# A change to a kernel

A Trainium2 kernel in raw Bass. Each change is traced through the code before it is run; then its result is given, and at the end why.

## The inputs

From the reference program:

~~~python
D_MODEL = 1024
BATCH = 1
SEQ = 256
DEPTH = 1
CHUNK = 64
Q_BLOCK = 128
A_HEADS = 8
A_HEAD_DIM = D_MODEL // 16
A_WIDTH = A_HEADS * A_HEAD_DIM
POOL_WINDOWS = (2, 4, 8, 16)
POOL_GROUPS = len(POOL_WINDOWS)
POOL_WIDTH = D_MODEL // 4
POOL_GROUP_DIM = POOL_WIDTH // POOL_GROUPS
CONV_WIDTH = D_MODEL // 4
CONV_K = 3
N_BRANCH = 3
MIX_WIDTH = A_WIDTH + POOL_WIDTH + CONV_WIDTH
D_FF = 4 * D_MODEL
RMS_EPS = 1e-6
NEG_INF = -1e30
IN_COLS = 3 * A_WIDTH + A_HEADS + POOL_WIDTH + 3 * CONV_WIDTH + N_BRANCH * D_MODEL
MIX_WIDTH_2 = D_MODEL
HEAD_DIM = 64
A_WIDTH_2 = D_MODEL // 4
B_WIDTH = D_MODEL // 2
C_WIDTH = D_MODEL // 4
A_HEADS_2 = A_WIDTH_2 // HEAD_DIM
B_HEADS = B_WIDTH // HEAD_DIM
C_GROUPS = C_WIDTH // HEAD_DIM
IN_COLS_2 = 2 * A_WIDTH_2 + 3 * B_WIDTH + 2 * C_WIDTH
CHUNK_2 = 128
MOBA_BLOCK = 256
MOBA_TOPK = 3
Q_BLK = 64
CONV_WIDTH_2 = 31
MEM_LEN = 256
X_HEADS = 4
X_HEAD_DIM = D_MODEL // X_HEADS
D_FF_2 = 4 * D_MODEL
EPS = 1e-6
def setup_inputs(seed=0):
    out = dict(first_inputs(seed))
    for name, value in second_inputs(seed + 1).items():
        if name != "x":
            out[name + "_2"] = value
    return out
def setup_inputs(seed=0):
    import zlib
    import numpy as np
    out = dict(_drawn_inputs(seed))
    spreads = {}
    factors = {'g_mix_post': 2.904,
     'g_ff_pre': 2.889,
     'g_ff_post': 3.222,
     'b_f': 64.0,
     'pool_scale': 2.904,
     'gate_ln_g_2': 14.076,
     'gate_ln_b_2': 35.165,
     'b_s_2': 25.903,
     'b_dw_2': 3.026,
     'conv_gn_b_2': 20.365,
     'conv_gn_g_2': 4.137,
     'post_ffn_g_2': 2.732}
    for name, (base, spread) in spreads.items():
        noise = np.random.default_rng([zlib.crc32(name.encode()), seed]).standard_normal(out[name].shape)
        drawn = base * np.exp(spread * noise) if base else spread * noise
        out[name] = __import__('jax').numpy.asarray(drawn.astype(out[name].dtype))
    for name, factor in factors.items():
        out[name] = (out[name] * factor).astype(out[name].dtype)
    return out
~~~

## The kernel

This version passes the check below. Parts that the changes do not touch are left out, as marked.

~~~python
from contextlib import ExitStack
import numpy as np
import concourse.bass as bass
import concourse.mybir as mybir
from concourse.alu_op_type import AluOpType as ALU
F32 = mybir.dt.float32
F32R = mybir.dt.float32r
ACT = mybir.ActivationFunctionType
AX = mybir.AxisListType
P = 128
D = 1024
S = 256
NT = S // P
KD = D // P
UK = 2
UN = 512
RING = 4
NEG = -1e30
EPS = 1e-6
NH, DH = 8, 64
# ... lines 21 to 43 left out
ATT1_AT = (5, 10, 15, 21)
# ... lines 45 to 51 left out
def unit_sources(t):
# ... lines 53 to 65 left out
    columns = (0, UN, 2 * UN, 3 * NH * DH + NH)
    units += [unit(w_in, j * UK * P, columns[i]) for j in range(RING) for i in FIRST_SLABS]
    for s in range(1, 8):
        units += slab(w_in, 3 * NH * DH + NH + s * UN)
# ... lines 70 to 108 left out
class Turn:
    NAMES = ("norm_squares", "norm_rstd", "normed", "turned", "turned_hi", "turned_lo")
    def __init__(self, shared, scaled_first):
# ... lines 112 to 116 left out
        self.lo = shared.stage("turned_lo", KD // 2)
# ... lines 118 to 136 left out
class Signals:
    def __init__(self, new):
# ... lines 139 to 156 left out
        self.xm, self.ff1t, self.mem, self.in2t = (Turn(turns, True) for _ in range(4))
# ... lines 158 to 164 left out
        self.att1, self.att2, self.cross = Attention(attentions), Attention(attentions), Attention(attentions)
# ... lines 166 to 169 left out
        self.fl_ps, self.fl_out, self.fl_neg, self.fl_ln, self.nlogf = (
            new("fl_ps"), new("fl_out"), new("fl_neg"), new("fl_ln"), new("nlogf"))
# ... lines 172 to 177 left out
        self.ff_shift_ps, self.ff_shift = new("ff_shift_ps"), new("ff_shift")
# ... lines 179 to 196 left out
class Memory:
    def __init__(self, nc, ctx):
# ... lines 199 to 202 left out
        self.lo = sb("lo_ring", [RING, UK, UN], F32R)
# ... lines 204 to 208 left out
        self.h_f32 = sb("h_f32", [KD, S])
# ... lines 210 to 218 left out
        self.v_tok = sb("v_tok", [NT, NH * DH])
# ... lines 220 to 237 left out
        self.w_fl = sb("w_fl", [KD, NH])
        self.fl = sb("forget_logits", [NT, NH])
        self.logf = sb("log_f", [NT, NH])
        self.nlogf8 = sb("minus_8_log_f", [NT, 2, NH])
        self.key_sums = sb("cum_by_keys", [S], F32R)
        self.low_rows = sb("minus_one_in_low_rows", [1])
        self.pick = sb("head_picker", [NH], F32R)
        self.cum8 = sb("cum_log_f_8", [NT, NH])
        self.bf_row = sb("b_f_row", [NH])
# ... lines 247 to 251 left out
        self.bank = [ctx.enter_context(nc.psum_tensor(f"bank{b}", [P, UN], F32)) for b in range(8)]
# ... lines 253 to 269 left out
        self.hid = self.h_f32[:, 0:4]
# ... lines 271 to 276 left out
        self.soft1 = [soft] * 4
# ... lines 278 to 304 left out
def parts():
    return [(e, tt, c0, c1) for e in range(2) for tt, (c0, c1) in enumerate(CUTS)]
def sp_program(nc, t, out, m, s):
# ... lines 308 to 313 left out
    def load_ada(a):
# ... lines 315 to 318 left out
        for i, src in enumerate(ada_source(t, a)):
            sp.dma_start(dst[:, :, i * S:i * S + S] if a < ADA_FIRST else dst.rearrange("p k n -> p (k n)"),
                         src).then_inc(s.ada_in[slot], DMA)
    for tt in range(NT):
# ... lines 323 to 341 left out
    for tt in range(NT):
# ... lines 343 to 345 left out
def act_program(nc, t, m, s):
    act = nc.scalar
    own = Own(act, s.act_own)
    bank, cols, stat, mix, gates = m.bank, m.cols, m.stat, m.mix, m.gates
# ... lines 350 to 371 left out
    def affine_hi(turn, gain, shift, pairs=range(KD // 2), src=m.chunk_ps):
        for b in pairs:
            act.wait_ge(*turn.turned.at(b + 1))
            act.activation(m.h_f32[:, 2 * b, :], src(2 * b), ACT.Identity, bias=shift[:, 2 * b:2 * b + 1],
                           scale=gain[:, 2 * b:2 * b + 1])
            own.then(act.activation(m.h_f32[:, 2 * b + 1, :], src(2 * b + 1), ACT.Identity,
                                    bias=shift[:, 2 * b + 1:2 * b + 2], scale=gain[:, 2 * b + 1:2 * b + 2]))
            act.copy(pair(m.h_hi, 2 * b), pair(m.h_f32, 2 * b)).then_inc(turn.hi.sem, 1)
# ... lines 380 to 394 left out
        for tt in range(NT):
# ... lines 396 to 402 left out
        for e, tt, c0, c1 in parts():
# ... lines 404 to 407 left out
    def normalize(a, g, soft):
        act.wait_ge(*a.recip.at(g + 1))
        _, _, rsum = m.pair_stats(g)
        for e, tt, c0, c1 in parts():
            i = 2 * e + tt
            ins = act.activation(soft[:, e, c0:c1], soft[:, e, c0:c1], ACT.Copy, scale=rsum[:, i:i + 1])
        ins.then_inc(a.prob.sem, 1)
    def take_turned(a, g, b, turned):
        act.wait_ge(*a.turned.at(g + 1))
        act.copy(turned[:, 0, :], bank[b][:, 0:384]).then_inc(a.probT.sem, 1)
    def attended_hi(a, g, b, tile, n=1):
        act.wait_ge(*a.out.at(g + 1))
        act.copy(m.br_hi[:, tile:tile + n].rearrange("p a s -> p (a s)"), bank[b][:, 0:n * S]).then_inc(a.br_hi.sem, 1)
    act.dma_start(cols[:, :], t["columns"]).then_inc(s.cols_in, DMA)
    act.wait_ge(s.cols_in, DMA)
    act.activation(m.silu_c[:, :], cols[:, 0:KD], ACT.Silu).then_inc(s.silu_ok, 1)
    for tt in range(NT):
        act.wait_ge(s.x_in[tt], DMA)
        square_sum(s.xm, tt, m.x)
    for tt in range(NT):
        scale_rows(s.xm, tt, m.x, m.norm)
    for b in (1, 2, 3):
        act.wait_ge(*s.xm.turned.at(b + 1))
        act.copy(pair(m.h_f32, 2 * b), bank[4 + b][:, :]).then_inc(s.x_turned, 1)
    hi(0)
    def affine_quarter(q):
        act.wait_ge(s.mix_cols, 2 * q + 2)
        if q:
            act.wait_ge(s.x_turned, q)
        affine_hi(s.xm, m.adacol[:, 8:16], m.adacol[:, 0:8], (q,), (lambda k: m.h_f32[:, k, :]) if q else m.chunk_ps)
    affine_quarter(0)
    for q in range(RING - 1):
        u = RING * q
        hi(u + 1)
        hi(u + 2)
        if q == 0:
            act.wait_ge(s.used, 1)
            act.copy(m.v_tok[:, 0, :], bank[4][:, :]).then_inc(s.v_part, 1)
        hi(u + 3)
        affine_quarter(q + 1)
        hi(u + 4)
    for u in range(9, 13):
        after(u)
    take_half(14, 0, pair(m.qT, 0), s.q_out)
    after(13)
    take_half(15, 2, pair(m.kT, 0), s.k_out)
    after(14)
    act.wait_ge(s.fl_neg, 1)
    own.then(act.activation(m.tmp16[:, 1, :], m.tmp16[:, 0, :], ACT.Exp))
    act.activation(m.tmp16[:, 0, :], m.tmp16[:, 1, :], ACT.Ln, bias=1.0).then_inc(s.fl_ln, 1)
    take_half(16, 6, pair(mix, 0), s.mixA_out)
    load_row(m.rows[:, 0, :], "b_ada", s.mix_rows_in, 2 * D)
    load_row(m.rowtmp[:, :], "g_mix_post", s.mix_rows_in)
    after(15)
    def attention1(step):
# ... lines 463 to 474 stand in the diff
        after(MIX_B + j)
        attention1(j)
# ... lines 477 to 482 stand in the diff
                    act.wait_ge(s.mixers_br, 2)
                for half in range(2):
                    act.activation(pair(gates, 4 * c + 2 * half), bank[2 * ((c + 1) % 2) + half][:, :],
                                   ACT.Sigmoid).then_inc(s.gates_out, 1)
            after(GATES + i)
            attention1(RING + i)
            if i == 13:
                act.wait_ge(s.mixers_ps, 1)
                act.wait_ge(s.conv_ok, 1)
                act.activation(m.br_hi[:, 4, :], bank[7][:, 0:S], ACT.Copy, scale=cols[:, C_POOL:C_POOL + 1])
                act.activation(m.br_hi[:, 5, :], bank[7][:, S:2 * S], ACT.Copy,
                               scale=cols[:, C_POOL + 1:C_POOL + 2]).then_inc(s.mixers_hi, 1)
                act.copy(m.br_hi[:, 6:8, :], m.conv_y1).then_inc(s.mixers_hi, 1)
        if c == 3:
            act.wait_ge(s.gate_row, 4)
            load_row(m.rows[:, 1, :], "b_ada", s.ff_rows_in, 5 * D)
            load_row(m.rowtmp[:, :], "g_ff_post", s.ff_rows_in)
    for n in range(2):
        for j in range(RING):
            after(BRANCH + RING * n + j)
        for i in range(2):
            act.wait_ge(s.merged_sum, 2 * n + i + 1)
            k = 4 * n + 2 * i
            act.copy(pair(m.h_hi, k), pair(m.h_f32, k)).then_inc(s.merged_hi, 1)
    act.dma_start(m.mem, t["mem_2"][0].rearrange("(a p) d -> p a d", p=P)).then_inc(s.mem_in, DMA)
    for n in range(2):
        for j in range(RING):
            if j == RING - 1:
                post_squares(s.post1, n, OUT_BANKS[n], OUT + RING * n + RING)
            if not (n == 1 and j == RING - 1):
                after(OUT + RING * n + j)
    act.wait_ge(s.ff_cols, 2)
    for tt in range(NT):
        act.wait_ge(*s.post1.x.at(tt + 1))
        square_sum(s.ff1t, tt, m.x)
    affine_hi(s.ff1t, m.adacol[:, 24:32], m.adacol[:, 16:24])
    after(FF1 - 1)
    load_row(m.rows[:, 0, :], "post_mix_g_2", s.post_mix_row_in)
    def turn_memory(step):
        if step == 0:
            act.wait_ge(s.mem_in, DMA)
            for tt in range(NT):
                square_sum(s.mem, tt, m.mem)
                scale_rows(s.mem, tt, m.mem, m.mem)
        if step == 2:
            gain_hi(s.mem, cols[:, G_MEM:G_MEM + KD], m.memT_hi, range(0, 2), m.mem_ps)
        if step == 4:
            gain_hi(s.mem, cols[:, G_MEM:G_MEM + KD], m.memT_hi, range(2, 4), m.mem_ps)
    def feed_forward(f, post, beside=None):
        def take_hidden(j, u_end, b0):
            act.wait_ge(s.used, u_end)
            if j:
                act.wait_ge(*f.made.at(j))
            for i in range(2):
# ... lines 537 to 542 left out
        for i in range(FF_STEPS - 1):
# ... lines 544 to 548 left out
            if beside:
                beside(i)
# ... lines 551 to 558 left out
    for tt in range(NT):
# ... lines 560 to 583 left out
    def follow(step):
        a = s.att2
        if step in (1, 2, 8, 9):
            g = (1, 2, 8, 9).index(step)
            exponentials(a, g, m.soft2[g])
        if step in (2, 3, 9, 10):
            g = (2, 3, 9, 10).index(step)
            normalize(a, g, m.soft2[g])
        if step in (4, 5, 11, 13):
# ... lines 593 to 597 left out
        if step in (13, 15):
# ... lines 599 to 633 left out
    for i, (n, k) in enumerate(OUT2_ORDER):
# ... lines 635 to 639 left out
        for tt in range(NT):
# ... lines 641 to 653 left out
        for tt in range(NT):
# ... lines 655 to 688 left out
    for i, (n, k) in enumerate(XO_ORDER):
# ... lines 690 to 698 left out
def dve_program(nc, m, s):
    dve = nc.vector
    own = Own(dve, s.dve_own)
    bank, cols, stat, mix, gates = m.bank, m.cols, m.stat, m.mix, m.gates
    ada_ops = [0]
    def lo(u):
        if u >= UNITS:
            return
        dve.wait_ge(s.hi_done, u + 1)
        dve.tensor_tensor(m.lo[:, m.slot(u)], m.raw[:, m.slot(u)], as_f32(m.hi[:, m.slot(u)]),
                          ALU.subtract).then_inc(s.lo_done, 1)
    def ada():
# ... lines 711 to 730 left out
        else:
# ... lines 732 to 735 left out
            ins = dve.scalar_tensor_tensor(out=acc, in0=w, scalar=m.silu_c[:, kc:kc + 1], in1=acc, op0=ALU.mult,
                                           op1=ALU.add)
# ... lines 738 to 744 left out
    def after(u):
        lo(u + RING)
# ... lines 747 to 751 left out
    def gain_lo(turn, gain, dst_hi, dst_lo, pairs=range(KD // 2), ps=m.chunk_ps):
        for b in pairs:
# ... lines 754 to 757 left out
            ins.then_inc(turn.lo.sem, 1)
    def affine_lo(turn, pairs=range(KD // 2)):
        for b in pairs:
            dve.wait_ge(*turn.hi.at(b + 1))
            dve.tensor_tensor(pair(m.h_lo, 2 * b), pair(m.h_f32, 2 * b), as_f32(pair(m.h_hi, 2 * b)),
                              ALU.subtract).then_inc(turn.lo.sem, 1)
# ... lines 764 to 766 left out
    def ada_columns(ps_ok, done, b, n, at, b_at, gain=None):
        dve.wait_ge(ps_ok, 8)
        dve.tensor_tensor(m.adacol[:, at:at + n], bank[b][:, 0:n], cols[:, B_ADA + b_at:B_ADA + b_at + n],
                          ALU.add).then_inc(done, 1)
        if gain is not None:
            dve.wait_ge(done, 1)
            last = m.adacol[:, at + n - KD:at + n]
            dve.scalar_tensor_tensor(out=last, in0=last, scalar=1.0, in1=cols[:, gain:gain + KD], op0=ALU.add,
                                     op1=ALU.mult).then_inc(done, 1)
    def ada_row(ps_ok, rows_in, done, dst, b0):
        dve.wait_ge(ps_ok, 1)
        dve.wait_ge(rows_in, 2 * DMA)
        for i in range(2):
            cs = slice(i * UN, i * UN + UN)
            dve.tensor_tensor(dst[:, cs], dst[:, cs], bank[b0 + i][:, :], ALU.add).then_inc(done, 1)
# ... lines 782 to 784 left out
        for tt in range(NT):
# ... lines 786 to 789 left out
    def post_add(post, width):
        dve.wait_ge(*post.scaled.at(2 * NT))
        dve.wait_ge(*post.rstd.at(1))
        for n in range(D // width):
            for tt in range(NT):
                cs = slice(n * width, n * width + width)
                dve.scalar_tensor_tensor(out=m.x[:, tt, cs], in0=m.norm[:, tt, cs], scalar=stat[:, 28 + tt:29 + tt],
                                         in1=m.x[:, tt, cs], op0=ALU.mult, op1=ALU.add).then_inc(post.x.sem, 1)
    def take_scores(a, g, b0, b1, soft, forget):
        dve.wait_ge(*a.scores.at(g + 1))
        mx, negmx, _ = m.pair_stats(g)
        for e, tt, c0, c1 in parts():
            src = bank[b1 if e else b0][:, c0:c1]
            keys = slice(P, S) if tt == 0 else slice(0, S)
            if forget:
                ins = dve.scalar_tensor_tensor(out=soft[:, e, c0:c1], in0=src,
                                               scalar=m.cum8[:, tt, 2 * g + e:2 * g + e + 1], in1=m.mask[:, keys],
                                               op0=ALU.add, op1=ALU.add)
            else:
                slope = 2.0 ** (-8.0 * (2 * g + e + 1) / NH)
                ins = dve.scalar_tensor_tensor(out=soft[:, e, c0:c1], in0=m.dist[:, keys], scalar=8.0 * slope, in1=src,
                                               op0=ALU.mult, op1=ALU.add)
        ins.then_inc(a.logits.sem, 1)
        dve.wait_ge(*a.logits.at(g + 1))
        for e, tt, c0, c1 in parts():
            i = 2 * e + tt
            ins = dve.tensor_reduce(mx[:, i:i + 1], soft[:, e, c0:c1], AX.X, ALU.max)
        own.then(ins)
        dve.tensor_scalar(negmx, mx, -0.125, None, ALU.mult).then_inc(a.max.sem, 1)
    def reciprocals(a, g):
        dve.wait_ge(*a.exp.at(g + 1))
        _, _, rsum = m.pair_stats(g)
        dve.reciprocal(rsum, rsum).then_inc(a.recip.sem, 1)
    def take_turned(a, g, b, turned):
        dve.wait_ge(*a.turned.at(g + 1))
        dve.tensor_copy(turned[:, 1, :], bank[b][:, 0:384]).then_inc(a.probT_odd.sem, 1)
    def attended_lo(a, g, b, tile, n=1):
        dve.wait_ge(*a.br_hi.at(g + 1))
        flat = slice(tile, tile + n)
        dve.tensor_tensor(m.br_lo[:, flat].rearrange("p a s -> p (a s)"), bank[b][:, 0:n * S],
                          as_f32(m.br_hi[:, flat].rearrange("p a s -> p (a s)")), ALU.subtract).then_inc(a.br.sem, 1)
    def split_to_branch(src, tile, n, done):
        ks = slice(tile, tile + n)
        own.then(dve.tensor_copy(m.br_hi[:, ks, :], src))
        dve.tensor_tensor(m.br_lo[:, ks, :], src, as_f32(m.br_hi[:, ks, :]), ALU.subtract).then_inc(done, 1)
    dve.wait_ge(s.cols_in, DMA)
    dve.wait_ge(s.silu_ok, 1)
    def norm_columns(q, b):
        def quarter(buf, at):
            return buf[:, at:at + 16].rearrange("p (a b) -> p a b", b=8)[:, :, 2 * q:2 * q + 2]
        dve.wait_ge(s.mix_cols_ps, q + 1)
        dve.tensor_tensor(quarter(m.adacol, 0), bank[b][:, 0:4].rearrange("p (a b) -> p a b", b=2),
                          quarter(cols, B_ADA), ALU.add).then_inc(s.mix_cols, 1)
        dve.wait_ge(s.mix_cols, 2 * q + 1)
        scale = m.adacol[:, 8 + 2 * q:10 + 2 * q]
        dve.scalar_tensor_tensor(out=scale, in0=scale, scalar=1.0, in1=cols[:, G_MIX + 2 * q:G_MIX + 2 * q + 2],
                                 op0=ALU.add, op1=ALU.mult).then_inc(s.mix_cols, 1)
    def add_values(q):
        dve.wait_ge(s.used, RING * q + 1)
        if q == 1:
            dve.wait_ge(s.v_part, 1)
        else:
            dve.wait_ge(s.v_sum, q - 1)
        v = m.v_tok[:, 0, :]
        dve.tensor_tensor(v, v, bank[4][:, :], ALU.add).then_inc(s.v_sum, 1)
# ... lines 855 to 864 stand in the diff
            ada()
        lo(u + 1)
        for _ in range(UK):
            ada()
        lo(u + 2)
        if q:
            add_values(q)
        for _ in range(UK):
            ada()
        lo(u + 3)
        norm_columns(q + 1, 4)
        if q < RING - 2:
            for _ in range(UK):
                ada()
        affine_lo(s.xm, (q + 1,))
        lo(u + 4)
        if q == 1:
            dve.wait_ge(s.consts_ok, 1)
            dve.wait_ge(s.ident_ok, 1)
            dve.tensor_tensor(m.pick[0:2 * NH, :], m.ident[0:2 * NH, 0:NH], m.ident[0:2 * NH, NH:2 * NH],
                              ALU.add).then_inc(s.pick_ok, 1)
            dve.reciprocal(m.rcount[:, :, 0:16], m.cnt16[:, 0:2, :]).then_inc(s.rcount_ok, 1)
    after(9)
    after(10)
    add_values(3)
    dve.tensor_copy(m.v_tok[:, 1, :], bank[5][:, :]).then_inc(s.v_sum, 1)
    after(11)
    after(12)
    take_half(14, 1, pair(m.qT, 2), s.q_out)
    after(13)
    take_half(15, 3, pair(m.kT, 2), s.k_out)
# ... lines 896 to 902 stand in the diff
    own.then(dve.tensor_scalar(m.tmp16[:, 0, :], flz, -1.0, None, ALU.mult))
    dve.tensor_tensor(m.tmp16[:, 0, :], m.tmp16[:, 0, :], flz, ALU.min).then_inc(s.fl_neg, 1)
    own.then(dve.tensor_scalar(m.tmp16[:, 2, :], flz, 0.0, None, ALU.min))
    after(14)
    take_half(16, 7, pair(mix, 2), s.mixA_out)
    dve.wait_ge(s.fl_ln, 1)
    lf = m.logf[:, :, :].rearrange("p a h -> p (a h)")
    own.then(dve.tensor_tensor(lf, m.tmp16[:, 2, :], m.tmp16[:, 0, :], ALU.subtract))
    for i in range(2):
        dve.tensor_scalar(m.nlogf8[:, :, i, :], m.logf[:, :, :], -8.0, None, ALU.mult).then_inc(s.nlogf, 1)
    after(15)
    def attention1(step):
        if step == 0:
            rows = slice(0, 2 * NH)
            dve.wait_ge(s.cum_ps, 1)
            dve.wait_ge(s.consts_ok, 1)
            dve.tensor_scalar(m.cum8[:, :, :].rearrange("p a h -> p (a h)"), bank[6][:, 0:2 * NH], -1.0, None,
                              ALU.mult).then_inc(s.cum_out, 1)
            own.then(dve.tensor_copy(m.key_round[rows, :], bank[7][rows, 0:S]))
            dve.scalar_tensor_tensor(out=m.key_sums[rows, :], in0=as_f32(m.key_round[rows, :]),
                                     scalar=m.low_rows[rows, :], in1=bank[7][rows, 0:S], op0=ALU.mult,
                                     op1=ALU.add).then_inc(s.key_sums, 1)
            dve.wait_ge(s.cum_out, 1)
            dve.wait_ge(s.mask_ok, 1)
        for g, at in enumerate(ATT1_AT):
            if step == at:
                take_scores(s.att1, g, 4, 5, m.soft1[g], True)
            if step == at + 2:
                reciprocals(s.att1, g)
            if step == at + 4:
                take_turned(s.att1, g, 7, m.turned1[g])
            if step == at + 5:
                attended_lo(s.att1, g, 6, g)
    for j in range(RING):
        if j == RING - 1:
            take_half(MIX_B + RING, 1, pair(mix, 6), s.mixB_out)
        attention1(j)
        after(MIX_B + j)
    for c in range(6):
        for j in range(RING):
# ... lines 943 to 949 stand in the diff
            if i == 13:
                dve.wait_ge(s.mixers_hi, 1)
                for tile in range(2):
                    ins = dve.scalar_tensor_tensor(out=m.br_lo[:, 4 + tile, :], in0=bank[7][:, tile * S:tile * S + S],
                                                   scalar=cols[:, C_POOL + tile:C_POOL + tile + 1],
                                                   in1=as_f32(m.br_hi[:, 4 + tile, :]), op0=ALU.mult, op1=ALU.subtract)
                ins.then_inc(s.mixers_br, 1)
                dve.wait_ge(s.mixers_hi, 2)
                dve.tensor_tensor(m.br_lo[:, 6:8, :], m.conv_y1, as_f32(m.br_hi[:, 6:8, :]),
                                  ALU.subtract).then_inc(s.mixers_br, 1)
    for n in range(2):
        for br, (units, banks) in enumerate(zip(((0, 1), (2,), (3,)), BRANCH_BANKS[n])):
            for j in units:
                u = BRANCH + RING * n + j
                if j == units[-1]:
                    dve.wait_ge(s.used, u + 1)
                    dve.wait_ge(s.gates_out, 12)
                    for i, b in enumerate(banks):
                        g = pair(gates, KD * br + 4 * n + 2 * i)
                        dve.tensor_tensor(g if br else pair(m.h_f32, 4 * n + 2 * i), g, bank[b][:, :],
                                          ALU.mult).then_inc(s.gated, 1)
                    if br == 2:
                        for i in range(2):
                            dve.wait_ge(s.merged_two, 2 * n + i + 1)
                            dve.wait_ge(s.gated, 6 * n + 4 + i + 1)
                            acc = pair(m.h_f32, 4 * n + 2 * i)
                            dve.tensor_tensor(acc, acc, pair(gates, KD * br + 4 * n + 2 * i),
                                              ALU.add).then_inc(s.merged_sum, 1)
                        lo(u + RING)
                        for i in range(2):
                            k = 4 * n + 2 * i
                            dve.wait_ge(s.merged_hi, 2 * n + i + 1)
                            dve.tensor_tensor(pair(m.h_lo, k), pair(m.h_f32, k), as_f32(pair(m.h_hi, k)),
                                              ALU.subtract).then_inc(s.merged_lo, 1)
                        ada_beside(u + RING)
                if br < 2:
                    after(u)
    for n in range(2):
        for j in range(RING):
            if j == RING - 1:
                post_scale(s.post1, n, OUT_BANKS[n], m.rows[:, 0, :])
            if n == 0 and j == 1:
                ada_columns(s.ff_cols_ps, s.ff_cols, 6, 8, 24, 32, G_FF)
            if n == 0 and j == 2:
                ada_row(s.ff_row_ps, s.ff_rows_in, s.ff_row, m.rows[:, 1, :], 4)
            if not (n == 1 and j == RING - 1):
                after(OUT + RING * n + j)
    post_add(s.post1, D)
    for tt in range(NT):
        scale_rows(s.ff1t, tt, m.x)
    affine_lo(s.ff1t)
    after(FF1 - 1)
    def turn_memory(step):
        if step == 2:
            dve.wait_ge(s.ff_row_ps, 1)
# ... lines 1005 to 1007 left out
    def feed_forward(f, post, row, width, beside=None):
# ... lines 1009 to 1029 left out
        for i in range(FF_STEPS - 1):
# ... lines 1031 to 1040 left out
            if beside:
                beside(i)
# ... lines 1043 to 1063 left out
    def conv_taps(n):
        for _ in range(n):
# ... lines 1066 to 1069 left out
            if k == 0:
                dve.wait_ge(s.glu, 1)
                ins = dve.tensor_scalar(m.conv_y2[:, tile, :], m.pad_u[:, tile, 0:S], w,
                                        cols[:, C_BDW + tile:C_BDW + tile + 1], ALU.mult, ALU.add)
            else:
                dve.wait_ge(done, k)
                ins = dve.scalar_tensor_tensor(out=m.conv_y2[:, tile, :], in0=m.pad_u[:, tile, k:k + S], scalar=w,
                                               in1=m.conv_y2[:, tile, :], op0=ALU.mult, op1=ALU.add)
# ... lines 1078 to 1085 left out
        for tt in range(NT):
# ... lines 1087 to 1090 left out
    def gate_scale():
        dve.wait_ge(s.gate_rstd, 1)
        for tt in range(NT):
# ... lines 1094 to 1097 left out
            dve.tensor_tensor(v, v, m.ln_rows[:, 1, :], ALU.add).then_inc(s.v_normed, 1)
            dve.wait_ge(s.v_normed, tt + 1)
    def gate_mix():
        dve.wait_ge(s.gate_mix_ps, 1)
        dve.wait_ge(s.u_ok, 1)
        for tile in range(2):
            for tt in range(NT):
                c = slice(tt * P, tt * P + P)
                ins = dve.tensor_tensor(m.ya[:, tile, c], bank[2][:, tile * S + tt * P:tile * S + tt * P + P],
                                        m.bs_row[:, tile, :], ALU.add)
# ... lines 1108 to 1115 left out
        if step in (4, 5, 11, 13):
            g = (4, 5, 11, 13).index(step)
            take_turned(a, g, pair_bank(g) + 1, m.turned2[g])
        if step in (0, 1, 6, 7):
            g = (0, 1, 6, 7).index(step)
            take_scores(a, g, pair_bank(g), pair_bank(g) + 1, m.soft2[g], False)
        if step in (2, 3, 9, 10):
# ... lines 1123 to 1130 left out
        if step in (13, 15):
# ... lines 1132 to 1167 left out
    for i, (n, k) in enumerate(OUT2_ORDER):
# ... lines 1169 to 1182 left out
        for tt in range(NT):
# ... lines 1184 to 1191 left out
        for tt in range(NT):
# ... lines 1193 to 1209 left out
        if step in (6, 7):
# ... lines 1211 to 1222 left out
    for i, (n, k) in enumerate(XO_ORDER):
# ... lines 1224 to 1233 left out
def pool_program(nc, t, m, s):
# ... lines 1235 to 1240 left out
    def rstd(sumsq, tmp, dst, n):
        own.then(pool.tensor_scalar(tmp, sumsq, 1.0 / n, EPS, ALU.mult, ALU.add))
        return pool.tensor_tensor(dst, tmp, m.half[:, 0:dst.shape[1]], ALU.pow)
    def norm_rows(turn):
        for tt in range(NT):
# ... lines 1246 to 1253 left out
    def post_rstd(post, factor=None):
        sums = stat[:, 20:24].rearrange("p (a b) -> p a b", b=2)
        pool.wait_ge(*post.squares.at(2 * NT))
        own.then(pool.tensor_tensor(stat[:, 24:26], sums[:, :, 0], sums[:, :, 1], ALU.add))
        if factor:
            own.then(pool.tensor_tensor(stat[:, 24:26], stat[:, 24:26], factor[1], ALU.mult))
        ins = rstd(stat[:, 24:26], stat[:, 26:28], stat[:, 28:30], D)
# ... lines 1261 to 1270 left out
    norm_rows(s.xm)
    def load_small(dst, src):
        pool.dma_start(dst, src).then_inc(s.small_in, DMA)
    fl_at = 3 * NH * DH
    load_small(m.w_fl[:, :, :], t["w_in"][0][:, fl_at:fl_at + NH].rearrange("(k p) n -> p k n", p=P))
    load_small(m.bf_row[:, :], t["b_f"][0:1, :].broadcast_to([P, NH]))
# ... lines 1277 to 1292 left out
    own.then(pool.memset(m.low_rows[0:NH, :], 0.0))
# ... lines 1294 to 1302 left out
    for g, w in enumerate(WINDOWS):
# ... lines 1304 to 1313 left out
    for tile in range(2):
# ... lines 1315 to 1319 left out
        for step in range(2 * tile + 2):
# ... lines 1321 to 1323 left out
            own.then(pool.tensor_tensor(dst[rows, shift:padw + S], src[rows, shift:padw + S],
                                        src[rows, 0:padw + S - shift], ALU.add))
# ... lines 1326 to 1337 left out
    for tile in range(2):
# ... lines 1339 to 1343 left out
        for k in range(TAPS3):
            w = cols[:, W_CONV + 2 * k + tile:W_CONV + 2 * k + tile + 1].to_broadcast([P, S])
            own.then(pool.tensor_tensor(tap if k else y, m.pad_u[:, tile, k:k + S], w, ALU.mult))
            if k:
                own.then(pool.tensor_tensor(y, y, tap, ALU.add))
        ins = pool.tensor_tensor(y, y, mix[:, 4 + tile, :], ALU.mult)
# ... lines 1350 to 1353 left out
    for n in range(2):
        for i in range(2):
            acc = pair(m.h_f32, 4 * n + 2 * i)
            pool.wait_ge(s.gated, 6 * n + 2 + i + 1)
            pool.tensor_tensor(acc, acc, pair(gates, KD + 4 * n + 2 * i), ALU.add).then_inc(s.merged_two, 1)
# ... lines 1359 to 1377 left out
def pe_program(nc, m, s):
    pe = nc.tensor
    bank, mix = m.bank, m.mix
    free = {}
    def claim(*banks):
        for b in banks:
            if b in free:
                pe.wait_ge(*free.pop(b))
# ... lines 1386 to 1389 left out
    def unit_features(u, k0, x_hi, x_lo, banks, first, last, tiles=4, beside=None):
        pe.wait_ge(s.lo_done, u + 1)
        slot = m.slot(u)
        for k in range(UK):
            for f in range(tiles):
                fc = slice(f * P, f * P + P)
                mm = three_passes(bank[banks[f // 2]][:, (f % 2) * S:(f % 2) * S + S], m.hi[:, slot, k, fc],
                                  m.lo[:, slot, k, fc], x_hi[:, k0 + k, :], x_lo[:, k0 + k, :],
                                  first and k == 0 and f % 2 == 0, last and k == UK - 1)
                if beside:
                    beside(tiles * k + f)
        return mm
    def unit_tokens(u, k0, x_hi, x_lo, outs, first, last, cols=slice(0, UN), start_first=True, beside=None):
        pe.wait_ge(s.lo_done, u + 1)
        slot = m.slot(u)
        for k in range(UK):
            for tt in range(NT):
                tok = slice(tt * P, tt * P + P)
                mm = three_passes(outs[tt], x_hi[:, k0 + k, tok], x_lo[:, k0 + k, tok], m.hi[:, slot, k, cols],
                                  m.lo[:, slot, k, cols], first[tt] and k == 0 and (start_first or tt == 0),
                                  last[tt] and k == UK - 1)
                if beside:
                    beside(NT * k + tt)
        return mm
    def features(u, j, x_hi, x_lo, b0, beside=None):
        unit_features(u, UK * j, x_hi, x_lo, (b0, b0 + 1), j == 0, j == RING - 1, beside=beside).then_inc(s.used, 1)
    def tokens(u, k0, x_hi, x_lo, b0, first, last, beside=None):
        unit_tokens(u, k0, x_hi, x_lo, (bank[b0][:, :], bank[b0 + 1][:, :]), (first,) * NT,
                    (last,) * NT, beside=beside).then_inc(s.used, 1)
    def transposes(turn, src, tt, chunks, ps=m.chunk_ps):
# ... lines 1420 to 1422 left out
                ins.then_inc(turn.turned.sem, 1)
    def keep_busy(n):
        for _ in range(n):
            pe.matmul(bank[7][:, :], m.h_hi[:, 0, 0:P], pair(m.h_hi, 0), start=True, stop=True)
    def turn_normed(turn, idle=0):
        claim(4, 5, 6, 7)
        keep_busy(idle)
        for tt in range(NT):
            pe.wait_ge(*turn.normed.at(tt + 1))
            transposes(turn, m.norm, tt, range(KD))
    def turn_x(turn, post, idle=0):
        claim(4, 5, 6, 7)
        keep_busy(idle)
        for n in range(2):
            for tt in range(NT):
                pe.wait_ge(*post.x.at(n * NT + tt + 1))
                transposes(turn, m.x, tt, range(n * KD // 2, (n + 1) * KD // 2))
    def ada_column(slot, b, i, done):
        pe.matmul(bank[b][:, i:i + 1], m.ada_acc[:, slot + i // 4, i % 4 * P:i % 4 * P + P], m.ones[:, 0:1], start=True,
                  stop=True, skip_group_check=True).then_inc(done, 1)
    def ada_columns(slot, slabs, b):
        for i in range(slabs):
            for j in range(4):
                mm = pe.matmul(bank[b][:, 4 * i + j:4 * i + j + 1], m.ada_acc[:, slot + i, j * P:j * P + P],
                               m.ones[:, 0:1], start=True, stop=True, skip_group_check=True)
        return mm
    def ada_row(slot, b0):
        claim(b0, b0 + 1)
        for i in range(2):
            mm = pe.matmul(bank[b0 + i][:, :], m.ones[:, :], m.ada_acc[:, slot + i, :], start=True, stop=True)
        return mm
    def memory_slab(u, n, b0, after=None):
        claim(b0, b0 + 1)
        for j in range(RING):
            if n < 2:
                features(u + j, j, m.memT_hi, m.memT_lo, b0)
            else:
                tokens(u + j, UK * j, m.memT_hi, m.memT_lo, b0, j == 0, j == RING - 1)
            if j == RING - 1:
                free[b0], free[b0 + 1] = (s.mem_out, 2 * n + 1), (s.mem_out, 2 * n + 2)
            if after:
                after(j)
    pe.wait_ge(s.ident_ok, 1)
    turn_normed(s.xm)
    for b in range(4):
        free[4 + b] = s.xm.hi.at(b + 1)
        if b:
            free[4 + b] = s.x_turned, b
    def norm_columns(q, b):
        claim(b)
        if q == 0:
            pe.wait_ge(s.ones_ok, 1)
        pe.wait_ge(s.ada_used, RING * q + RING)
        ada_columns(q, 1, b).then_inc(s.mix_cols_ps, 1)
# ... lines 1477 to 1491 stand in the diff
        pe.wait_ge(s.upper_ok, 1)
        upper = m.upper_f32
        b = bank[6]
        pe.matmul(b[:, 0:NH], upper[:, 0:P], m.nlogf8[:, 0, 0, :], start=True, stop=True)
        pe.matmul(b[:, NH:2 * NH], m.ones[:, :], m.nlogf8[:, 0, 0, :], start=True, stop=False)
        pe.matmul(b[:, NH:2 * NH], upper[:, 0:P], m.nlogf8[:, 1, 0, :], start=False, stop=True)
        rows = slice(0, 2 * NH)
        twice = m.nlogf8[:, :, :, :].rearrange("p a i h -> p a (i h)")
        pe.matmul(bank[7][rows, 0:S], twice[:, 0, :], upper, start=True, stop=False)
        pe.matmul(bank[7][rows, P:S], twice[:, 1, :], upper[:, 0:P], start=False, stop=True).then_inc(s.cum_ps, 1)
        free[6], free[7] = (s.cum_out, 1), (s.key_sums, 1)
    norm_columns(0, 0)
    for q in range(RING):
        for j, i in enumerate(FIRST_SLABS):
            u = RING * q + j
            if j == RING - 1 and q < RING - 1:
                norm_columns(q + 1, 4)
            if q == 0:
                claim(2 * i, 2 * i + 1)
            if j == 0:
                pe.wait_ge(*s.xm.lo.at(q + 1))
            if i == 2:
                claim(4)
                unit_tokens(u, UK * q, m.h_hi, m.h_lo, (bank[4][:, :], bank[5][:, :]), (True, q == 0),
                            (True, q == RING - 1)).then_inc(s.used, 1)
                free[4] = (s.v_sum, q) if q else (s.v_part, 1)
            else:
                features(u, q, m.h_hi, m.h_lo, 2 * i, beside=forget_logits if u == 15 else None)
            if u == 13:
                free[0] = free[1] = s.q_out, 2
    free[5] = s.v_sum, 4
    free[2] = free[3] = s.k_out, 2
    free[6] = free[7] = s.mixA_out, 2
    def score(a, g, banks, forget, i):
        e, tt, c0, c1 = parts()[i]
        rows = slice(64 * e, 64 * e + 64)
        b = bank[banks[e]]
        mm = pe.matmul(b[:, c0:c1], m.qT[rows, g, tt * P:tt * P + P], m.kT[rows, g, 0:c1 - c0], start=True,
                       stop=not forget, skip_group_check=True)
        if forget:
            head = 2 * g + e
            mm = pe.matmul(b[:, c0:c1], m.pick[0:2 * NH, head:head + 1].to_broadcast([2 * NH, P]),
                           m.key_sums[0:2 * NH, 0:c1 - c0], start=False, stop=True, skip_group_check=True)
        if i == 3:
            mm.then_inc(a.scores.sem, 1)
            free[banks[0]] = free[banks[1]] = a.logits.at(g + 1)
    def scores(a, g, banks):
        for i in range(4):
            score(a, g, banks, False, i)
    def turn_prob(a, g, banks, soft):
        claim(*banks)
        pe.wait_ge(*a.prob.at(g + 1))
        for e in range(2):
            for c in range(0, 3 * P, P):
                ins = pe.transpose(bank[banks[e]][:, c:c + P], soft[:, e, c:c + P], m.ident[:, :])
        ins.then_inc(a.turned.sem, 1)
        free[banks[0]], free[banks[1]] = a.probT.at(g + 1), a.probT_odd.at(g + 1)
    def attend(a, g, b, turned):
        claim(b)
        pe.wait_ge(*a.probT.at(g + 1))
        pe.wait_ge(*a.probT_odd.at(g + 1))
        for e in range(2):
            vc = slice((2 * g + e) * DH, (2 * g + e) * DH + DH)
            o = bank[b][64 * e:64 * e + 64]
            pT = turned[:, e, :]
            pe.matmul(o[:, 0:P], m.v_tok[:, 0, vc], pT[:, 0:P], start=True, stop=True)
            pe.matmul(o[:, P:S], m.v_tok[:, 0, vc], pT[:, P:S], start=True, stop=False)
            mm = pe.matmul(o[:, P:S], m.v_tok[:, 1, vc], pT[:, S:S + P], start=False, stop=True)
        mm.then_inc(a.out.sem, 1)
        free[b] = a.br.at(g + 1)
    def scores1(step):
        if step not in ATT1_AT:
            return None
        g = ATT1_AT.index(step)
        def beside(i):
            if i == 0:
                claim(4, 5)
                if g == 0:
                    pe.wait_ge(s.q_out, 2)
                    pe.wait_ge(s.k_out, 2)
                    pe.wait_ge(s.key_sums, 1)
                    pe.wait_ge(s.pick_ok, 1)
            if i % 2 == 0:
                score(s.att1, g, (4, 5), True, i // 2)
        return beside
    def ff_shift(i):
        if i == 0:
            claim(0)
            pe.wait_ge(s.ada_used, 32)
        ada_column(2, 0, i, s.ff_shift_ps)
        if i == 7:
            free[0] = s.ff_shift, 1
    def ff_cols(i):
        if i == 0:
            claim(6)
            pe.wait_ge(s.ada_used, 40)
        ada_column(0, 6, 2 * i, s.ff_cols_ps)
        ada_column(0, 6, 2 * i + 1, s.ff_cols_ps)
        if i == 3:
            free[6] = s.ff_cols, 1
    def attention1(step):
        if step == 0:
            cumulative()
        for g, at in enumerate(ATT1_AT):
            if step == at + 4:
                turn_prob(s.att1, g, (6, 7), m.soft1[g])
            if step == at + 5:
                if g == 0:
                    pe.wait_ge(s.v_sum, 4)
                attend(s.att1, g, 6, m.turned1[g])
    claim(0, 1)
    for j in range(RING):
        features(MIX_B + j, j, m.h_hi, m.h_lo, 0, beside=scores1(j))
        attention1(j)
    free[0] = free[1] = s.mixB_out, 2
    for c in range(6):
        b0 = 2 * ((c + 1) % 2)
        claim(b0, b0 + 1)
# ... lines 1610 to 1616 stand in the diff
                ada_row(0, 0).then_inc(s.gate_row_ps, 1)
                free[0], free[1] = (s.gate_row, 1), (s.gate_row, 3)
            if i == 13:
                claim(7)
                pe.wait_ge(s.pooled, 1)
                pe.wait_ge(s.wpool_in, 4 * DMA)
                for tile in range(2):
                    mm = pe.matmul(bank[7][:, tile * S:tile * S + S], m.wpool[:, tile, :], m.pooled[:, tile, :],
                                   start=True, stop=True)
                mm.then_inc(s.mixers_ps, 1)
                free[7] = s.mixers_br, 1
        free[b0], free[b0 + 1] = (s.gates_out, 2 * c + 1), (s.gates_out, 2 * c + 2)
    for n in range(2):
        for br, (units, banks) in enumerate(zip(((0, 1), (2,), (3,)), BRANCH_BANKS[n])):
            claim(*banks)
            if n == 0 and br == 0:
                pe.wait_ge(*s.att1.br.at(4))
            if n == 0 and br:
                pe.wait_ge(s.mixers_br, br)
            for j in units:
                unit_features(BRANCH + RING * n + j, UK * j, m.br_hi, m.br_lo, banks, j == units[0],
                              j == units[-1]).then_inc(s.used, 1)
            for i, b in enumerate(banks):
                free[b] = s.gated, 6 * n + 2 * br + i + 1
    for n in range(2):
        b0 = OUT_BANKS[n][0]
        claim(b0, b0 + 1)
        for j in range(RING):
            pe.wait_ge(s.merged_lo, j + 1)
            tokens(OUT + RING * n + j, UK * j, m.h_hi, m.h_lo, b0, j == 0, j == RING - 1,
                   beside=ff_cols if n == 0 and j == 0 else None)
            if n == 0 and j == 1:
                pe.wait_ge(s.ada_used, ADA_UNITS)
                ada_row(2, 4).then_inc(s.ff_row_ps, 1)
                free[4], free[5] = (s.ff_row, 1), (s.ff_row, 3)
        free[b0], free[b0 + 1] = s.post1.scaled.at(2 * n + 1), s.post1.scaled.at(2 * n + 2)
    def turn_memory(step):
        if step in (1, 3):
            claim(2, 3)
            pe.wait_ge(*s.mem.normed.at(NT))
            for tt in range(NT):
                transposes(s.mem, m.mem, tt, range(2 * step - 2, 2 * step + 2), m.mem_ps)
            free[2], free[3] = s.mem.lo.at(step), s.mem.lo.at(step + 1)
    def feed_forward(f, t, post, beside=None):
        def first_slab(u0, b0, before):
            for q in range(RING):
                if before:
                    pe.wait_ge(*t.lo.at(q + 1))
                features(u0 + q, q, m.h_hi, m.h_lo, b0)
        def second_slab(u0, step, tile0):
            pe.wait_ge(*f.made.at(step + 1))
            for q in range(RING):
                tokens(u0 + q, tile0 + UK * (q % 2), m.br_hi, m.br_lo, 4 + 2 * (q // 2), step == 0 and q % 2 == 0,
                       step == FF_STEPS - 1 and q % 2 == 1)
        u = f.u0
        claim(2, 3)
        first_slab(u, 2, True)
        free[2] = free[3] = f.relu.at(2)
        u += RING
        claim(0, 1, 4, 5, 6, 7)
        for i in range(FF_STEPS - 1):
# ... lines 1678 to 1681 left out
            if beside:
                beside(i)
# ... lines 1684 to 1687 left out
        free[0] = free[1] = f.relu.at(2 * FF_STEPS)
# ... lines 1689 to 1692 left out
    def turn_in2(j):
        if j == 2:
            turn_normed(s.in2t)
            for b in range(4):
                free[4 + b] = s.in2t.lo.at(b + 1)
    pe.wait_ge(*s.mem.lo.at(4))
    memory_slab(MEM_K0, 0, 2, turn_in2)
    claim(0, 1)
    for j in range(RING):
        pe.wait_ge(*s.in2t.lo.at(j + 1))
        features(GLU2 + j, j, m.h_hi, m.h_lo, 0)
    free[0], free[1] = (s.glu, 1), (s.glu_sig, 1)
    claim(2, 3)
    for j in range(RING):
        features(Q2 + j, j, m.h_hi, m.h_lo, 2)
    free[2] = free[3] = s.q2_out, 2
    claim(0, 1)
    for j in range(RING):
        features(K2 + j, j, m.h_hi, m.h_lo, 0)
    free[0] = free[1] = s.k2_out, 2
    def pair_banks(g):
        return (4, 5) if g % 2 == 0 else (6, 7)
    def scores2(g):
        claim(*pair_banks(g))
# ... lines 1717 to 1724 left out
    def gate_mix():
        claim(2)
        pe.wait_ge(s.v_normed, 2)
        pe.wait_ge(s.wsT_ok, 1)
        for h in range(4):
            for tt in range(NT):
                c0 = (h // 2) * S + tt * P
                mm = pe.matmul(bank[2][64 * (h % 2):64 * (h % 2) + 64, c0:c0 + P], m.vg[:, tt, h * 64:h * 64 + 64],
                               m.ws_T[:, h, :], start=True, stop=True)
        mm.then_inc(s.gate_mix_ps, 1)
        free[2] = s.gate_mixed, 1
    def conv_center():
        claim(5)
# ... lines 1738 to 1741 left out
    def conv_norm():
        pe.wait_ge(s.conv_sq, 1)
        for tile in range(2):
            for tt in range(NT):
                c = 4 * tile + 2 * tt
                mm = pe.matmul(bank[5][:, c:c + 2], m.conv_sq[:, tile * S + tt * P:tile * S + tt * P + P],
                               m.blockmean[:, 0:P:64], start=True, stop=True)
        mm.then_inc(s.conv_var_ps, 1)
        free[5] = s.conv_var, 1
    def conv_silu():
        claim(5)
        pe.wait_ge(s.conv_rstd, 1)
        for tile in range(2):
            for tt in range(NT):
                for g in range(2):
                    c = 16 + 4 * tile + 2 * tt + g
                    mm = pe.matmul(bank[5][64 * g:64 * g + 64, tile * S + tt * P:tile * S + tt * P + P],
                                   m.stat[:, c:c + 1].to_broadcast([P, 64]), m.ident[:, :], start=True, stop=True)
        mm.then_inc(s.conv_scale_ps, 1)
        free[5] = s.conv_scaled, 1
    def follow(step):
        if step in (0, 1, 6, 7):
# ... lines 1764 to 1768 left out
        if step in (4, 5, 11, 13):
            turn2((4, 5, 11, 13).index(step))
        if step in (13, 15):
# ... lines 1772 to 1781 left out
    claim(0, 1)
# ... lines 1783 to 1790 left out
    claim(2, 3)
# ... lines 1792 to 1797 left out
    claim(0, 1, 2, 3)
    for i, (n, k) in enumerate(OUT2_ORDER):
# ... lines 1800 to 1809 left out
    def turn_xq(j):
        if j == 1:
            turn_x(s.xqt, s.post2)
            for b in range(4):
                free[4 + b] = s.xqt.lo.at(b + 1)
    memory_slab(MEM_V1, 3, 0, turn_xq)
    def cross_scores(h):
        b = 4 + h % 2
        claim(b)
        pe.wait_ge(s.xq_out[h // 2], 2)
        for tt in range(NT):
            for c in range(2):
                k = 2 * h + c
                mm = pe.matmul(bank[b][:, tt * S:tt * S + S], mix[:, k, tt * P:tt * P + P], m.mem_k[:, k, :],
                               start=(c == 0), stop=(c == 1))
        mm.then_inc(s.cross.scores.sem, 1)
        free[b] = s.cross.exp.at(h + 1)
    def cross_turn(h):
        claim(6)
# ... lines 1829 to 1834 left out
        free[6] = s.cross.probT.at(h + 1)
    def cross_attend(h):
        claim(7)
        pe.wait_ge(*s.cross.probT.at(h + 1))
        for c in range(2):
            for kt in range(NT):
                fc = slice(h * XD + c * P, h * XD + c * P + P)
                mm = pe.matmul(bank[7][:, c * S:c * S + S], m.mem_v[:, kt, fc], m.probT[:, h % 2, kt * S:kt * S + S],
                               start=(kt == 0), stop=(kt == 1))
        mm.then_inc(s.cross.out.sem, 1)
        free[7] = s.cross.br.at(h + 1)
# ... lines 1846 to 1860 left out
    for c in range(2):
        b0 = 2 - 2 * c
        claim(b0, b0 + 1)
        for j in range(RING):
            if c == 0:
                pe.wait_ge(*s.xqt.lo.at(j + 1))
# ... lines 1867 to 1869 left out
        free[b0] = free[b0 + 1] = s.xq_out[c], 2
# ... lines 1871 to 1874 left out
    claim(0, 1, 2, 3)
    for i, (n, k) in enumerate(XO_ORDER):
# ... lines 1877 to 1882 left out
    for b in range(4):
        free[4 + b] = s.ff2t.lo.at(b + 1)
# ... lines 1885 to 1918 left out
~~~

## The check

Each version is built for the chip and then run in the instruction-level simulator with its race detector on. The run must end, and the outputs must be finite and agree with the reference within bounds. A version can fail by a data race, a semaphore race, a deadlock, NaN or inf, wrong values, a read of memory that it has not written, or a refusal by the build. The simulator fills memory that was never written with NaN and refuses most reads of bytes that still belong to an earlier tile.

## Change 1, to the kernel above

~~~diff
--- before.py
+++ after.py
@@ -463,12 +463,14 @@
         for g, at in enumerate(ATT1_AT):
             if step == at + 1:
                 exponentials(s.att1, g, m.soft1[g])
-            if step == at + 2:
-                normalize(s.att1, g, m.soft1[g])
             if step == at + 4:
                 take_turned(s.att1, g, 6, m.turned1[g])
             if step == at + 5:
                 attended_hi(s.att1, g, 6, g)
+    def normalize1(step):
+        for g, at in enumerate(ATT1_AT):
+            if step == at + 2:
+                normalize(s.att1, g, m.soft1[g])
     for j in range(RING):
         if j == RING - 1:
             take_half(MIX_B + RING, 0, pair(mix, 4), s.mixB_out)
@@ -477,6 +479,7 @@
     for c in range(6):
         for j in range(RING):
             i = RING * c + j
+            normalize1(RING + i)
             if j == RING - 1:
                 act.wait_ge(s.used, GATES + i + 1)
                 if c == 3:
@@ -855,10 +858,10 @@
     for _ in range(KD):
         ada()
     norm_columns(0, 0)
+    lo(0)
+    affine_lo(s.xm, (0,))
     for _ in range(UK):
         ada()
-    affine_lo(s.xm, (0,))
-    lo(0)
     for q in range(RING - 1):
         u = RING * q
         for _ in range(UK):
@@ -896,7 +899,7 @@
     dve.wait_ge(s.fl_ps, 1)
     dve.wait_ge(s.small_in, SMALL_LOADS * DMA)
     for tt in range(NT):
-        ins = dve.tensor_tensor(m.fl[:, tt, :], bank[0][:, tt * NH:tt * NH + NH], m.bf_row[:, :], ALU.add)
+        ins = dve.tensor_tensor(m.fl[:, tt, :], bank[4][:, tt * NH:tt * NH + NH], m.bf_row[:, :], ALU.add)
     ins.then_inc(s.fl_out, 1)
     dve.wait_ge(s.fl_out, 1)
     flz = m.fl[:, :, :].rearrange("p a h -> p (a h)")
@@ -943,7 +946,7 @@
             i = RING * c + j
             attention1(RING + i)
             after(GATES + i)
-            if c == 4 and j == 1:
+            if c == 4 and j == 2:
                 ada_columns(s.ff_shift_ps, s.ff_shift, 0, 8, 16, 24)
             if c == 2 and j == 1:
                 ada_row(s.gate_row_ps, s.mix_rows_in, s.gate_row, m.rows[:, 0, :], 0)
@@ -1477,15 +1480,15 @@
         free[b] = s.mix_cols, 2 * q + 1
     def forget_logits(i):
         if i == 0:
-            claim(0)
+            claim(4)
             pe.wait_ge(s.small_in, SMALL_LOADS * DMA)
         tt = i // 4
         for k in (2 * (i % 4), 2 * (i % 4) + 1):
-            mm = pe.matmul(bank[0][:, tt * NH:tt * NH + NH], m.h_f32[:, k, tt * P:tt * P + P], m.w_fl[:, k, :],
+            mm = pe.matmul(bank[4][:, tt * NH:tt * NH + NH], m.h_f32[:, k, tt * P:tt * P + P], m.w_fl[:, k, :],
                            start=(k == 0), stop=(k == KD - 1), skip_group_check=True)
         if i == 7:
             mm.then_inc(s.fl_ps, 1)
-            free[0] = s.fl_out, 1
+            free[4] = s.fl_out, 1
     def cumulative():
         claim(6, 7)
         pe.wait_ge(s.nlogf, 2)
@@ -1610,7 +1613,7 @@
         for j in range(RING):
             i = RING * c + j
             features(GATES + i, j, m.h_hi, m.h_lo, b0,
-                     beside=ff_shift if (c, j) == (4, 0) else scores1(RING + i))
+                     beside=ff_shift if (c, j) == (4, 2) else scores1(RING + i))
             attention1(RING + i)
             if c == 2 and j == 1:
                 pe.wait_ge(s.ada_used, 24)
~~~

### Trace

1. Hunks in order.
 - ACT `attention1`: the `step == at + 2` normalize leaves it and becomes `normalize1(step)`. Touches soft1, rsum, `recip`, `prob`.
 - ACT gates loop: `normalize1(RING + i)` at the top of each trip, ahead of the gate activations and `after(GATES + i)`.
 - DVE prologue: `lo(0)`, `affine_lo(s.xm, (0,))`, then two `ada()`. Before it was two `ada()`, `affine_lo`, `lo(0)`.
 - DVE forget logits: source bank 0 becomes bank 4.
 - DVE `ada_columns(s.ff_shift_ps, ...)`: from (c,j) = (4,1) to (4,2).
 - PE `forget_logits`: claim, matmuls and free entry go from bank 0 to bank 4.
 - PE gates loop: `ff_shift` beside (4,0) becomes beside (4,2).

2. Is every normalize still issued? `ATT1_AT = (5, 10, 15, 21)`, so at+2 is 7, 12, 17, 23. `RING + i` runs 4 to 27, so the calls fall at i = 3, 8, 13, 19, one per g. The MIX_B loop covers steps 0 to 3 and had none. Four `prob` increments remain, in g order.

3. Can the earlier wait block ACT in a cycle? `normalize` waits `a.recip.at(g + 1)`. DVE `reciprocals` runs in `attention1(RING + i)`, ahead of DVE's `after(GATES + i)`, and waits `a.exp.at(g + 1)`, issued by ACT at step at+1 in the previous trip.
 For i = 3, DVE must first finish `after(GATES+2)`, which includes `lo(GATES+6)` waiting `hi_done`. The prologue and `after(9)` place ACT's hi four units ahead as well (`hi(12)` is the last of the prologue), so ACT's `after(GATES+2)` has supplied that one. The body of ACT's `after` is left out; DVE's matching `lo(u + RING)` is printed.
 For i = 13, DVE's wait on `mixers_hi` comes after its reciprocals and its `after`, so ACT can reach it. For i = 8, the `ada_row` wait is at i = 9. i = 19 is taken in step 7.

4. Does the moved normalize race on data? All four `soft1` entries are one buffer. ACT exponentials write it, `exp` reports, DVE inverts rsum, `recip` reports, and ACT then rescales. The recip wait follows completion of the exponentials through DVE, so the same-engine read is covered by semaphores and not by queue order. PE's `turn_prob` at at+4 waits `prob`. The next DVE write of soft, at step 10 for g=1, follows DVE's own `take_turned` at step 9, which waits `turned` 1, after the transposes. The chain closes.

5. DVE prologue: can `lo(0)` wait for something that DVE has yet to do? It needs `hi_done` 1. ACT issues `hi(0)` after its three copies out of banks 5 to 7, which wait for `xm.turned` from PE. PE's `turn_normed` precedes its first `norm_columns` and needs only the normed rows and the identity. `affine_lo` needs `xm.hi` 1. ACT gives it in `affine_quarter(0)` after `mix_cols` 2, which DVE's `norm_columns(0, 0)` has already incremented.
 The two `ada()` are still before `norm_columns(1, 4)`: 8 ops before the loop, then 2 here and 2+2+2 in trip q=0, makes 16. At two ops per unit, matching 8 ops for `ada_used` 4, this gives the 8 that PE waits for. The SP load order is left out; no printed line makes the load of unit 0 depend on ada ops 9 and 10.

6. Bank 4 for the forget logits. `forget_logits` runs beside u = 15, that is q = 3, j = 3. Which event owns bank 4 then? The v slab is j = 0 (`used, RING * q + 1`), so at u = 12 the code does `claim(4)`, writes, and sets `free[4] = (s.v_sum, q)` = (v_sum, 3). `norm_columns` uses bank 4 only for q < 3, so nothing changes the entry before u = 15.
 - v_sum values: `add_values(1)`, `(2)`, `(3)` give 1, 2, 3, and the bank 5 copy gives 4. A wait for 3 therefore means that the q=3 sum has read bank 4.
 - DVE reaches `add_values(3)` after `after(10)`, waiting `used` 13, which PE gives at u = 12. There is no cycle at u = 15.
 - Does a start clear a live sum? The Trainium skill (PSUM) says `first_mm` clears bits over the whole bank and the quadrants written, without touching data. Bank 4's v group has stopped at every q and is already read. Bank 5 holds its own bits. Within bank 4, tt = 0 runs k = 0..7 for i = 0..3 before tt = 1 starts, so the second start clears only finished bits.
 - Reader: DVE waits `fl_ps` 1, attached to the last of these matmuls, and reads bank 4 columns 0 to 15, as written. One PSUM input with an SBUF bias is legal for the vector engine.
 - Next owner: `free[4] = s.fl_out, 1`. After the loop only 5, 2, 3, 6, 7 are set, so it survives. `scores1` at step 5 claims 4 and 5 and waits for `fl_out`, incremented by the second add. No PE write meets the DVE read.
 - Bank 0: u = 13 sets `free[0] = free[1] = s.q_out, 2`. Nothing pops 0 until `claim(0, 1)` for MIX_B, so both halves of q are out first. No old `fl_out` dependency is missed, because bank 0 is no longer read for it.

7. `ff_shift` beside (4,2): does it displace a score? i = 18 is step 22, absent from ATT1_AT; step 21 is (4,1). The vacated (4,0) is step 20 and yields None. All scores remain.
 Bank 0 during c = 4: b0 = 2*((5)%2) = 2, so features use 2 and 3. `claim(0)` pops (gates_out, 7) from c = 3, taken by ACT at i = 15. After eight columns, `free[0] = s.ff_shift, 1`, and c = 5 (b0 = 0) claims it at i = 20. DVE reads at i = 18 with `ps_ok` 8, a wait for the last column, and increments `ff_shift`.
 If DVE had stayed at (4,1), would it stall? It moved with PE, so its wait comes after `after(GATES+18)`. PE's `features(GATES+18)` needs `lo_done` of that unit, made at DVE's `after(GATES+14)`. ACT at i = 19 waits recip 4, DVE waits `ff_shift_ps`, and PE at i = 18 needs only logits 3, probT 3 and gates_out 7, all from earlier ACT or DVE trips. No cycle.

8. Could `ada_acc` slot 2 be rewritten before the later matmuls read it? `ada_used` 32 completes slots 2 and 3. Units 33 to 40 fill slots 0 and 1 (`ff_cols` at 40), and 41 to 48 fill 2 and 3 (`ff_row`). The body of `ada` and its pace are left out. The printed demand is 24 at i = 9, 32 at i = 16 originally, 40 at the first OUT unit (i = 32). A rewrite by i = 18 would need nine or more further units; no printed line suggests it. The consumer of adacol 16:24 waits `ff_cols` 2, later on the same DVE chain.

9. Weighing. The riskiest new access is the forget logits' start in bank 4, closed by `free[4] = (s.v_sum, q)` on entry and `free[4] = s.fl_out, 1` on exit. The moved normalize is closed by the recip wait. The only residue is the hidden reuse guard of `ada_acc` and the SP order. The forecast is that the version passes.

Verdict before the run: it passes the check (chance of passing: 90 in 100).

### Result

The version passed the check. It also gave the right result on a Trainium2 chip.

## Why change 1 passed

A near version deadlocked:

~~~text
DeadlockException: Deadlock detected!
simulate(): machine quiescent with 34 timeline(s) still parked — deadlock:
  core 0 I-2250: parked on SemWait { wait: SyncWait { sync_type: semaphore, id: 152, ant_name: Some("scores"), wait_mode: sem_ge_imm, wait_value: Some(4), wait_reg: None }, receive_overhead_ns: 7 }
  core 0 I-232: parked on SemWait { wait: SyncWait { sync_type: semaphore, id: 105, ant_name: Some("lo_done"), wait_mode: sem_ge_imm, wait_value: Some(42), wait_reg: None }, receive_overhead_ns: 0 }
[cut]
~~~

From that version to this one:

~~~diff
--- before.py
+++ after.py
@@ -947,5 +947,5 @@
             attention1(RING + i)
             after(GATES + i)
-            if c == 4 and j == 1:
+            if c == 4 and j == 2:
                 ada_columns(s.ff_shift_ps, s.ff_shift, 0, 8, 16, 24)
             if c == 2 and j == 1:
@@ -1614,5 +1614,5 @@
             i = RING * c + j
             features(GATES + i, j, m.h_hi, m.h_lo, b0,
-                     beside=ff_shift if (c, j) == (4, 1) else scores1(RING + i))
+                     beside=ff_shift if (c, j) == (4, 2) else scores1(RING + i))
             attention1(RING + i)
             if c == 2 and j == 1:
~~~

The fragile place is the `beside` argument of the gate units. It holds one callback, so a trip that passes `ff_shift` issues no score. By the code, `ATT1_AT = (5, 10, 15, 21)` and `scores1` gets `RING + i`, so g = 3 is scored at i = 17, which is (4,1). This version keeps that trip free with `ff_shift if (c, j) == (4, 2)`; i = 18 is step 22, where `scores1` returns None.

The near version put `ff_shift` at (4,1). `score(s.att1, 3, ...)` was then never issued, and its `mm.then_inc(a.scores.sem, 1)` was lost. The vector engine's `take_scores` for g = 3 waits `a.scores.at(g + 1)`, which is the parked wait on `scores` for 4. It runs in `attention1(21)`, before `after(GATES + 17)`, whose `lo(u + RING)` makes unit GATES + 21. With GATES likely 20, that unit is 41, and the `lo_done` value 42 that the second parked wait asks for is never reached. That wait is likely not the tensor engine's read of unit 41: at c = 5 its `claim(0, 1)` already waits `ff_shift` 1, which the vector engine would give only after its parked wait. The waiter probably stands in left-out lines, such as a load that reuses a ring slot. The message names no engine, so the owner of the second wait is inferred, though both values fit.

The bank move is held by `free[4] = (s.v_sum, q)` before the forget logits and `free[4] = s.fl_out, 1` after them. The moved `normalize` is held by its own wait on `a.recip.at(g + 1)`.

The trace in hindsight. The forecast was right. Step 7 decided it: "step 21 is (4,1)" and "All scores remain", the fact on which the near version failed. One part of step 7 is false: "PE at i = 18 needs only logits 3, probT 3 and gates_out 7". `ff_shift` also has `pe.wait_ge(s.ada_used, 32)`, and the unit waits for its `lo_done`, which the same step had just named. Steps 3, 5 and 8 rested partly on left-out bodies: `after` on the scalar engine, the load order, and `ada`. The pass shows no deadlock or reported race from them in this run. The chip run gave the right result, but does not by itself prove every ordering there.

To carry over. When a callback slot in an unrolled loop carries one job per trip, and a change moves one job to another trip, compute that trip's step number and check that the callback it displaces would have issued nothing, above all no semaphore increment that another engine waits for.
